# A change to a kernel

A Trainium2 kernel in raw Bass. Each change is traced through the code before it is run; then its result is given, and at the end why.

## The inputs

From the reference program:

~~~python
D_MODEL = 2048
BATCH = 1
SEQ = 256
DEPTH = 1
DEC_BATCH = 8
DEC_SEQ = 16
PAST_LEN = 128
CHUNK = 64
HEAD_DIM = 128
A_HEADS = 8
A_LEFT_CHUNKS = 8
A_WINDOW = A_LEFT_CHUNKS * CHUNK
REL_CLIP = 128
B_HEADS = 8
FOX_QBLOCK = 128
A_WIDTH = A_HEADS * HEAD_DIM
B_WIDTH = B_HEADS * HEAD_DIM
PEER_HEADS = 8
PEER_NKEYS = 128
PEER_EXPERTS = PEER_NKEYS * PEER_NKEYS
PEER_TOPK = 16
PEER_QDIM = 256
PEER_HALF = PEER_QDIM // 2
PEER_TOK_BLOCK = 64
FORGET_BIAS_INIT = 3.0
EPS = 1e-6
IN_SPLITS = (A_WIDTH, A_WIDTH, A_WIDTH, B_WIDTH, B_WIDTH, B_WIDTH, B_HEADS, D_MODEL, D_MODEL)
IN_WIDTH = sum(IN_SPLITS)
ATT_SCALE = HEAD_DIM ** -0.5
kernel_name = "hybrid_stream_chunkband_fox_peer_step"
_drawn_inputs = setup_inputs
def setup_inputs(seed: int = 0) -> dict:
    key = jax.random.key(seed)
    ks = jax.random.split(key, 24)
    nrm = lambda k, shape, scale: jax.random.normal(k, shape, jnp.float32) * scale
    la = min(A_WINDOW, PAST_LEN)
    return {
        "x_prompt": nrm(ks[0], (BATCH, SEQ, D_MODEL), 1.0),
        "x_sample": nrm(ks[1], (DEC_BATCH, DEC_SEQ, D_MODEL), 1.0),
        "cache_a_k": nrm(ks[2], (DEPTH, DEC_BATCH, la, A_HEADS, HEAD_DIM), 1.0),
        "cache_a_v": nrm(ks[3], (DEPTH, DEC_BATCH, la, A_HEADS, HEAD_DIM), 1.0),
        "cache_b_k": nrm(ks[4], (DEPTH, DEC_BATCH, PAST_LEN, B_HEADS, HEAD_DIM), 1.0),
        "cache_b_v": nrm(ks[5], (DEPTH, DEC_BATCH, PAST_LEN, B_HEADS, HEAD_DIM), 1.0),
        "cache_b_lf": jax.nn.log_sigmoid(FORGET_BIAS_INIT + nrm(ks[6], (DEPTH, DEC_BATCH, PAST_LEN, B_HEADS), 1.0)),
        "ln1": 1.0 + nrm(ks[7], (DEPTH, D_MODEL), 0.02),
        "w_in": nrm(ks[8], (DEPTH, D_MODEL, IN_WIDTH), D_MODEL ** -0.5),
        "b_f": FORGET_BIAS_INIT + nrm(ks[9], (DEPTH, B_HEADS), 0.5),
        "qn_a": 1.0 + nrm(ks[10], (DEPTH, HEAD_DIM), 0.02),
        "kn_a": 1.0 + nrm(ks[11], (DEPTH, HEAD_DIM), 0.02),
        "qn_b": 1.0 + nrm(ks[12], (DEPTH, HEAD_DIM), 0.02),
        "kn_b": 1.0 + nrm(ks[13], (DEPTH, HEAD_DIM), 0.02),
        "rel_bias": nrm(ks[14], (DEPTH, A_HEADS, 2 * REL_CLIP + 1), 0.1),
        "w_br_a": nrm(ks[15], (DEPTH, A_WIDTH, D_MODEL), A_WIDTH ** -0.5),
        "w_br_b": nrm(ks[16], (DEPTH, B_WIDTH, D_MODEL), B_WIDTH ** -0.5),
        "w_out": nrm(ks[17], (DEPTH, D_MODEL, D_MODEL), D_MODEL ** -0.5),
        "ln2": 1.0 + nrm(ks[18], (DEPTH, D_MODEL), 0.02),
        "w_pq": nrm(ks[19], (DEPTH, D_MODEL, PEER_HEADS * PEER_QDIM), D_MODEL ** -0.5),
        "sub_keys": nrm(ks[20], (DEPTH, 2, PEER_NKEYS, PEER_HALF), PEER_HALF ** -0.5),
        "peer_u": nrm(ks[21], (DEPTH, PEER_EXPERTS, D_MODEL), D_MODEL ** -0.5),
        "peer_v": nrm(ks[22], (DEPTH, PEER_EXPERTS, D_MODEL), PEER_HEADS ** -0.5),
    }
def setup_inputs(seed=0):
    import zlib
    import numpy as np
    out = dict(_drawn_inputs(seed))
    spreads = {}
    factors = {'ln1': 2.809, 'qn_a': 6.964, 'qn_b': 5.464, 'kn_b': 2.753, 'rel_bias': 3.186, 'ln2': 4.038}
    for name, (base, spread) in spreads.items():
        noise = np.random.default_rng([zlib.crc32(name.encode()), seed]).standard_normal(out[name].shape)
        drawn = base * np.exp(spread * noise) if base else spread * noise
        out[name] = __import__('jax').numpy.asarray(drawn.astype(out[name].dtype))
    for name, factor in factors.items():
        out[name] = (out[name] * factor).astype(out[name].dtype)
    return out
~~~

## The kernel

This version passes the check below. Parts that the changes do not touch are left out, as marked.

~~~python
from contextlib import ExitStack
import concourse.bass as bass
# ... lines 3 to 8 stand in the diff
P = 128
D = 2048
KT = D // P
TT = 3
T = TT * P
CW = 512
HC = CW // P
NCH = D // CW
KP = 4
NP = KT // KP
HEADS = 8
GROUPS = HEADS // HC
WIDTH = HEADS * P
STREAMS = 8
SQ = P // STREAMS
CHUNK = 64
TOPK = 16
PH = 8
SLOTS = PH * TOPK
TURN = 4
TURNS = SLOTS // TURN
IDX = 4
DC = D // 2
QUAD = 4
QUADS = P // QUAD
UBUF = (8, 6)
STEPS = 9
FEW = TOPK // 2
RANK = 2 * P
# ... lines 38 to 43 stand in the diff
OUT_HALVES = (2, 2, 2, 2)
QUERY_HALVES = (2, 2, 0, 0)
HEAD_SLOTS = SLOTS // NCH
CONSTS = 15
EPS = 1e-6
ATT_SCALE = float(P) ** -0.5
MASKED = -1e30
FCOL = 6 * WIDTH
GCOL = FCOL + HEADS
CHUNKS = 6 * GROUPS + 5 * NCH
GATES, OUT, PQ = 6 * GROUPS, 6 * GROUPS + 3 * NCH, 6 * GROUPS + 4 * NCH
class Count:
    def __init__(self, sem, by=1):
        self.sem, self.value, self.by = sem, 0, by
    def inc(self, ins):
        ins.then_inc(self.sem, self.by)
        self.value += self.by
class Place:
    def __init__(self):
        self.halves = 0
    @property
    def turns(self):
        return self.halves // 2
    def first(self, tau):
        return tau == 0
    def next(self, halves):
        steps = [divmod(self.halves + k, 2) for k in range(halves)]
        self.halves += halves
        return steps
class Front:
    def __init__(self, sem, name, tiles, chunk0, streams):
        self.tiles, self.n, self.tokens, self.chunk0, self.streams = tiles, len(tiles), len(tiles) * P, chunk0, streams
        self.v_bank = 1 if streams else 0
        self.blocks = 2 if streams else 3
        self.segments = [(0, 2)] if streams else [(0, 1), (1, 2)]
        self.own = slice(tiles[0], tiles[-1] + 1)
        self.x_loaded = sem(f"x_loaded_{name}")
        self.xT_loaded = sem(f"xT_loaded_{name}")
        self.x_squared = sem(f"x_squared_{name}")
        self.rstd_ready = sem(f"rstd_ready_{name}")
        self.f_done = sem(f"f_done_{name}")
        self.z_each = sem(f"z_each_{name}")
        self.z_ready = sem(f"z_ready_{name}")
        self.z_steps = sem(f"z_steps_{name}")
        self.lf_ready = sem(f"lf_ready_{name}")
        self.xT_scaled = sem(f"xT_scaled_{name}")
        self.proj_read = sem(f"proj_read_{name}")
# ... lines 91 to 123 left out
    def after(self, c, s=NP - 1):
        return NP * (self.chunk0 + c) + s + 1 + NP
class Experts:
    def __init__(self, sem, name, first, turns, urow, vrow):
# ... lines 128 to 130 left out
        self.u_free = sem(f"u_free_{name}")
# ... lines 132 to 135 left out
class Prompt:
    def __init__(self, sem, urow, vrow, dense, ES):
        self.urow, self.vrow, self.dense = urow, vrow, dense
        own = [sem(f"u_loaded{n}_r") for n in range(6)]
        self.u_loaded = own[:2] + ES.u_loaded + ES.v_loaded + own[2:]
        self.u_base = [0] * 2 + [16 * SLOTS // 2] * 2 + [16 * SLOTS // 4] * 4 + [0] * 4
        self.v_loaded = [sem(f"v_loaded{n}_r") for n in range(len(vrow))]
        self.u_free = sem("u_free_r")
# ... lines 144 to 147 left out
        self.pair_placed = sem("pair_placed")
        self.act_turned = sem("act_turned")
        self.act_placed = sem("act_placed")
        self.grid_made = sem("grid_made")
        self.apart = sem("apart")
        self.j_hot = sem("j_hot")
        self.i_hot = sem("i_hot")
        self.a_hot = sem("a_hot")
# ... lines 156 to 160 left out
def build(nc, a):
    with ExitStack() as ctx:
# ... lines 163 to 166 left out
        bigs = sb("bigs", [P, 8 * D])
        bigr = sb("bigr", [P, 9 * D])
        hr = sb("hr", [P, 2 * D])
        yTr = sb("yTr", [P, 2 * D])
        spare = sb("spare", [P, 3 * DC])
        rows = bigs[:, 0:4 * D].rearrange("p (n d) -> p n d", n=4)
        xTs = bigs[:, 4 * D:5 * D].rearrange("p (k n) -> p k n", k=KT)
        yTs = bigs[:, 5 * D:6 * D]
        xn2s = bigs[:, 6 * D:7 * D]
        hs = bigs[:, 7 * D:8 * D]
        wring = bigr[:, 0:4 * D].rearrange("p (a b c) -> p a b c", a=NP, b=KP)
        xTr = bigr[:, 4 * D:6 * D].rearrange("p (k n) -> p k n", k=KT)
        work = bigr[:, 6 * D:9 * D]
        stage = sb("stage", [P, 2, CW])
# ... lines 181 to 205 left out
        eidx_s = sb("eidx_s", [P, SLOTS], U32)
        gates_s = sb("gates_s", [P, SLOTS])
        idxnow = sb("idxnow", [P, IDX, TURN], U32)
        pair = fold[:, 0:4 * P].rearrange("p (t n s) -> p t n s", t=2, n=2)
        pairT = [fold[:, n * P:(n + 2) * P].rearrange("p (n s) -> p n s", n=2) for n in (6, 18)]
        rdots, ractT, gates_r = (fold[:, n * P:(n + 2) * P].rearrange("p (t s) -> p t s", t=2) for n in (8, 12, 14))
        hidx, eidx_r = (fold[:, n * P:(n + 2) * P].bitcast(U32).rearrange("p (t s) -> p t s", t=2) for n in (10, 4))
        iotaP = fold[:, 16 * P:17 * P]
# ... lines 214 to 232 left out
        made = sem("made")
        biasS_loaded = sem("biasS_loaded")
        biasR_loaded = sem("biasR_loaded")
        masksS_ready = sem("masksS_ready")
        masksR_ready = sem("masksR_ready")
        ln2_loaded = sem("ln2_loaded")
        lf_stored = sem("lf_stored")
        ss_ready = sem("ss_ready")
        root_done = sem("root_done")
        cache_loaded = [sem("ck_loaded"), sem("cv_loaded")]
        best_ready = sem("best_ready")
        gate_exp = sem("gate_exp")
        picked = sem("picked")
        y_stored = sem("y_stored")
        dve_order = sem("dve_order")
        sp_turn = sem("sp_turn")
        pool_turn = sem("pool_turn")
        S = Front(sem, "s", (2,), 0, True)
        R = Front(sem, "r", (0, 1), CHUNKS, False)
        def lay(F, xT, att, y, h, mixed, xn2, prob):
            F.xT, F.h = xT, h
            F.yT = y.rearrange("p (s j n) -> p s j n", s=2, j=HEADS)
            w = HC * F.tokens
            F.qT, F.kT = (att[:, i * w:(i + 1) * w].rearrange("p (j n) -> p j n", j=HC) for i in range(2))
            F.v = att[:, 2 * w:3 * w].rearrange("p (t c) -> p t c", t=F.n)
            F.lfb = att[:, 3 * w:4 * w].rearrange("p (t j n) -> p t j n", t=F.n, j=HC)
            F.mT = mixed[:, 0:KT * F.tokens].rearrange("p (k n) -> p k n", k=KT)
            F.gate = mixed[:, KT * F.tokens:KT * F.tokens + 2 * F.n * CW].rearrange("p (s t c) -> p s t c", s=2, t=F.n)
            F.xn2 = xn2
            F.pkeys = y.rearrange("p (t b n) -> p t b n", t=F.n, b=2 * PH)
            F.pqT = normed[:, 0:F.n, :].rearrange("p t c -> p (t c)").rearrange("p (j n) -> p j n", j=HC)
            F.prob, F.probT = (prob[:, i * 6 * P:i * 6 * P + 2 * F.blocks * P].rearrange("p (w n) -> p w n", w=2)
                               for i in range(2))
        lay(S, xTs, hs[:, :], yTs[:, :], hs[:, :].rearrange("p (t d) -> p t d", t=1), work,
            xn2s[:, :].rearrange("p (t d) -> p t d", t=1), pwork)
        lay(R, xTr, hr[:, :], yTr[:, :], hr[:, :].rearrange("p (t d) -> p t d", t=2), work,
            work[:, 0:2 * D].rearrange("p (t d) -> p t d", t=2), pwork)
        ckT = work[:, 0:2 * D].rearrange("p (j b n) -> p j b n", j=HC, b=STREAMS)
        cv = yTr[:, :].rearrange("p (j b n) -> p j b n", j=HC, b=STREAMS)
        biasS = work[:, 2 * D:3 * D].rearrange("p (w h n) -> p w h n", w=2, h=HEADS)
        biasR = work[:, 0:D].rearrange("p (w h n) -> p w h n", w=2, h=HEADS)
        ln2b = spare[:, 0:D]
        S.junk, R.junk = rows[:, 0, :], work[:, 0:D]
        xTs_flat = xTs[:, :, :].rearrange("p k n -> p (k n)")
        xTr_flat = xTr[:, :, :].rearrange("p k n -> p (k n)")
        wflat = wring[:, :, :, :].rearrange("p a b c -> p a (b c)")
        ES = Experts(sem, "s", 2 * SLOTS, TURNS, [rows[:, n, :] for n in (0, 1)],
# ... lines 280 to 295 stand in the diff
        @block.sync
        def _(sp):
            def chunk(n, pieces):
                for s, (w, k0, col) in enumerate(pieces):
                    sp.wait_ge(piece_done, NP * n + s + 1)
                    if not isinstance(n, int):
                        sp.sem_inc(sp_turn, 1)
                    src = w[k0 * P:(k0 + KP) * P, bass.ds(col, CW)].rearrange("(k p) c -> p k c", p=P)
                    sp.dma_start(wring[:, s, :, :], src).then_inc(w_loaded[s], 16)
            def full(w, col):
                return [(w, KP * s, col) for s in range(NP)]
            sp.dma_start(ln1s[:, :], a["ln1"]).then_inc(S.xT_loaded, 16)
            sp.dma_start(xTs[:, :, :], a["xTs"].rearrange("p (k n) -> p k n", k=KT)).then_inc(S.xT_loaded, 16)
            for F in (S, R):
                c0 = F.chunk0
                for G in range(2 * GROUPS):
                    br, g = G // GROUPS, G % GROUPS
                    for c in range(3):
                        chunk(c0 + 3 * G + c, full(a["w_in"], (3 * br + c) * WIDTH + g * CW))
                        if F is S and G == 0 and c == 0:
                            sp.dma_start(S.h, a["x"][2 * P:T, :].rearrange("(t p) d -> p t d", p=P)
                                         ).then_inc(S.x_loaded, 16)
                with sp.Fori(0, NCH) as i:
                    n = i * 3 + (c0 + GATES)
                    chunk(n, full(a["w_in"], GCOL + i * CW))
                    chunk(n + 1, full(a["w_in"], GCOL + D + i * CW))
                    chunk(n + 2, [(a["w_br_a"], 0, i * CW), (a["w_br_a"], KP, i * CW),
                                  (a["w_br_b"], 0, i * CW), (a["w_br_b"], KP, i * CW)])
                sp.wait_ge(F.y_copied, 2 * HEADS)
                sp.wait_ge(F.v_stored, 16 * 2 * GROUPS * F.n)
                sp.dma_start(F.h, a["x"][F.tiles[0] * P:(F.tiles[-1] + 1) * P, :].rearrange("(t p) d -> p t d", p=P)
                             ).then_inc(F.x_again, 16)
                with sp.Fori(0, NCH) as i:
                    chunk(i + (c0 + OUT), full(a["w_out"], i * CW))
                with sp.Fori(0, NCH) as i:
                    chunk(i + (c0 + PQ), full(a["w_pq"], i * CW))
            sp.wait_ge(ES.v_free, len(ES.vrow) + SLOTS)
            sp.dma_start(a["y"][2 * P:T, :], hs[:, :]).then_inc(y_stored, 16)
            for i in range(P):
# ... lines 335 to 342 stand in the diff
            for t in range(2):
                sp.wait_ge(ER.y_summed, 2 * (t + 1))
                sp.wait_ge(ER.v_free, SLOTS * (t + 1))
                sp.dma_start(a["y"][t * P:(t + 1) * P, :], R.h[:, t, :]).then_inc(y_stored, 16)
            sp.wait_ge(y_stored, 16 * TT)
        @block.gpsimd
        def _(pool):
            order = Count(made)
            def link(ins):
                order.inc(ins)
                pool.wait_ge(made, order.value)
            def select(m, keep, base, pattern, rows_by, fill):
                return pool.affine_select(out=m, in_=m, compare_op=keep, fill=fill, base=base, pattern=pattern,
                                          channel_multiplier=rows_by)
            for dst, src in ((bfs[:, :], a["b_f"].partition_broadcast(P)),
                             (wf[:, :, :], a["w_f"].rearrange("p (k h) -> p k h", k=KT)),
                             (clf[:, :, :], a["clf"].rearrange("p (h b) -> p h b", h=HEADS)),
                             (subT[:, :, :], a["subT"].rearrange("p (s n) -> p s n", s=2)),
                             (gains[:, 0, :], a["qn_a"].partition_broadcast(P)),
                             (gains[:, 1, :], a["kn_a"].partition_broadcast(P)),
                             (gains[:, 2, :], a["qn_b"].partition_broadcast(P)),
                             (gains[:, 3, :], a["kn_b"].partition_broadcast(P))):
                pool.dma_start(dst, src).then_inc(small_loaded, 16)
            link(pool.memset(ident[:, :], 0.0))
            link(select(ident[:, :], ALU.not_equal, 0, [[-1, P]], 1, 1.0))
            link(pool.memset(tri[:, :], 1.0))
            link(select(tri[:, :], ALU.is_ge, 0, [[1, P]], -1, 0.0))
            link(pool.memset(stri[:, :], 1.0))
            link(select(stri[:, :], ALU.is_gt, 0, [[-1, P]], 1, 0.0))
            starts, ends = [[-SQ, STREAMS], [0, SQ]], [[SQ, STREAMS], [0, SQ]]
            link(pool.tensor_copy(triB[:, :], tri[:, :]))
            link(select(triB[:, :].rearrange("p (b n) -> p b n", b=STREAMS), ALU.is_ge, 0, starts, 1, 0.0))
            link(pool.tensor_scalar_mul(ntri[:, :], tri[:, :], -1.0))
            link(pool.tensor_scalar_mul(ntriB[:, :], triB[:, :], -1.0))
            link(pool.iota(ranks[:, :], pattern=[[RANK, TOPK + 1]], base=0, channel_multiplier=0))
            link(pool.memset(maskC[:, :], 0.0))
            link(select(maskC[:, :], ALU.is_ge, 0, [[-1, P]], 1, MASKED))
            link(pool.tensor_copy(maskO[:, :], maskC[:, :]))
            link(select(maskO[:, :].rearrange("p (b n) -> p b n", b=STREAMS), ALU.is_gt, SQ, ends, -1, MASKED))
            assert order.value == CONSTS
            pool.wait_ge(piece_done, NP + 3)
            for w, rel in enumerate(("relC", "relD")):
                pool.dma_start(biasS[:, w, :, :], a[rel].rearrange("p (h n) -> p h n", h=HEADS)
                               ).then_inc(biasS_loaded, 16)
            def load_caches(G):
                half = HC * STREAMS * P
                lo = (G % GROUPS) * half
                k, w = (("ckT_a", "cv_a"), ("ckT_b", "cv_b"))[G // GROUPS]
                for sm, dst, src, used in ((cache_loaded[0], ckT, a[k], S.st_done), (cache_loaded[1], cv, a[w], S.y_done)):
                    if G:
                        pool.wait_ge(used, HC * G)
                    elif used is S.y_done:
# ... lines 395 to 417 left out
            pool.iota(iotaP, pattern=[[1, P]], base=0, channel_multiplier=0,
                      allow_small_or_imprecise_dtypes=True).then_inc(ER.grid_made, 1)
# ... lines 420 to 430 left out
            def turn(E, tau, at, first=False):
                if not first:
                    pool.wait_ge(E.u_free, tau * TURN)
                    pool.sem_inc(pool_turn, 1)
                pool.tensor_copy(idxnow[:, at, :], eidx_s[:, bass.ds(tau * TURN, TURN)]).then_inc(E.idx_now, 1)
                pool.wait_ge(E.idx_now, tau + 1)
                NU, NV = len(E.urow), len(E.vrow)
                for s in range(TURN):
                    gather(E, a["peer_u"], E.urow[s % NU], E.u_loaded[s % NU], E.u_free, tau * TURN + s + 1,
                           idxnow[:, at, s:s + 1])
                    if not first:
                        gather_v(E, tau - 1, (at - 1) % IDX, s)
            def gather_v(E, tau, at, s):
                NV = len(E.vrow)
                gather(E, a["peer_v"], E.vrow[s % NV], E.v_loaded[s % NV], E.v_free, tau * TURN + s + 1,
                       idxnow[:, at, s:s + 1])
            pool.wait_ge(picked, 1)
            turn(ES, 0, 0, first=True)
            for tau in range(1, IDX):
                turn(ES, tau, tau)
            pool.wait_ge(picked, NCH)
            with pool.Fori(1, ES.turns // IDX) as m:
                for q in range(IDX):
                    turn(ES, m * IDX + q, q)
            for s in range(TURN):
                gather_v(ES, ES.turns - 1, IDX - 1, s)
            for k in range(2 * SLOTS):
                t, s = divmod(k, SLOTS)
# ... lines 459 to 461 left out
                if 2 <= k < 4:
                    pool.wait_ge(ES.u_free, SLOTS + k - 1)
                elif 4 <= k < UBUF[0]:
                    pool.wait_ge(ES.v_free, SLOTS + k - 3)
                elif t and u >= UBUF[0] and s < UBUF[1]:
                    pool.wait_ge(piece_done, R.after(PQ + NCH - 1, s - 2))
                elif k >= UBUF[0]:
                    pool.wait_ge(ER.u_free, last_dot(u, k) + 1)
# ... lines 470 to 473 left out
            for k in range(2 * SLOTS):
                t, s = divmod(k, SLOTS)
                if k >= VBUF:
                    pool.wait_ge(ER.v_free, k - VBUF + 1)
                elif k == VBUF - 1:
                    pool.wait_ge(ER.u_free, last_dot(1) + 1)
# ... lines 480 to 486 left out
        def _(pe):
# ... lines 488 to 510 left out
            def group(F, G, fill):
# ... lines 512 to 549 left out
                def scores(j):
# ... lines 551 to 570 left out
                    elif last is None:
# ... lines 572 to 631 left out
            def front(F):
# ... lines 633 to 643 left out
                def gates_and_branches(i, filled=False):
# ... lines 645 to 657 left out
                    for t in range(n):
                        pe.wait_ge(F.mixed, i * n + t + 1)
                        pe.wait_ge(F.m_placed, i * n + t + 1)
                        for j in range(HC):
                            last = pe.transpose(ps[:, 6 + t % 2, j * P:(j + 1) * P], stage[:, t, j * P:(j + 1) * P],
# ... lines 663 to 668 left out
                def turn_h(i):
                    for t in range(n):
# ... lines 671 to 674 left out
                        for j in range(HC):
                            last = pe.transpose(ps[:, 6 + u % 2, j * P:(j + 1) * P], stage[:, t, j * P:(j + 1) * P],
# ... lines 677 to 695 left out
                def turn_pq(i):
                    turn_tiles(F, n * i, F.pq_read, F.pq_turned, F.pq_placed, lambda t: stage[:, t, :])
# ... lines 698 to 720 left out
            def scatter(t):
                for q in range(QUADS):
                    g = QUADS * t + q
                    b = g % 2
                    pe.wait_ge(ER.i_hot, g + 1)
                    pe.wait_ge(ER.a_hot, g + 1)
                    if g >= 2:
                        pe.wait_ge(ER.g_placed, g - 1)
                    for n in range(QUAD):
                        last = mm(ps[:, 4 + b, n * P:(n + 1) * P], hot_a[t][:, b, n, :], hot_i[:, b, n, :],
                                  start=(n == 0), stop=True, **sk)
                    last.then_inc(ER.g_done, 1)
            def dense():
                pe.wait_ge(ER.g_placed, 2 * QUADS)
# ... lines 735 to 750 left out
        def _(act):
# ... lines 752 to 756 left out
            def expert_gelu(E, tau):
                act.wait_ge(E.u_free, tau * TURN + (TURN + len(E.urow)))
# ... lines 759 to 771 left out
            def log_sigmoid(F):
                z, w = lfw[:, 0, F.own, :], lfw[:, 1, F.own, :]
                act.wait_ge(F.z_ready, 1)
                act.activation(w, z, ACT.Abs).then_inc(F.z_steps, 1)
                act.wait_ge(F.z_steps, 1)
                act.activation(w, w, ACT.Exp, scale=-1.0).then_inc(F.z_steps, 1)
                act.wait_ge(F.z_steps, 2)
                act.activation(w, w, ACT.Ln, bias=1.0).then_inc(F.z_steps, 1)
            def front(F, experts):
# ... lines 781 to 783 left out
                def place(u0, dst, turned, placed):
                    for t in range(n):
                        act.wait_ge(turned, u0 + t + 1)
                        act.activation(dst[:, :, t * P:(t + 1) * P], blocks(6 + (u0 + t) % 2), ACT.Copy
                                       ).then_inc(placed, 1)
                def scale(t):
                    return rstd[:, 0, t0 + t:t0 + t + 1]
                for G in range(2 * GROUPS):
                    H0, br, cols = HC * G, "ab"[G // GROUPS], slice((G % GROUPS) * CW, (G % GROUPS + 1) * CW)
                    for c in range(2):
                        act.wait_ge(piece_done, F.after(3 * G + c))
                        for t in range(n):
# ... lines 796 to 798 left out
                            act.activation(stage[:, t, :], ps[:, 2 * c + t, :], ACT.Copy, scale=scale(t)
# ... lines 800 to 810 left out
                    for t in range(n):
                        act.activation(F.v[:, t, :], ps[:, F.v_bank + t, :], ACT.Copy, scale=scale(t)).then_inc(F.proj_read, 1)
# ... lines 813 to 825 left out
                    def copy_cached(j):
                        if F.streams:
                            act.wait_ge(F.st_done, H0 + j + 1)
                            act.activation(cst[:, j % 2, :], ps[:, 3, 0:P], ACT.Copy).then_inc(F.st_copied, 1)
                    def exps(j):
                        act.wait_ge(F.max_ready, H0 + j + 1)
                        for w, (m, k) in enumerate(F.segments):
                            x = F.prob[:, j % 2, m * P:(m + k) * P]
                            last = act.activation(x, x, ACT.Exp, bias=nmax[:, j % 2, w:w + 1],
                                                  accum_out=rowsum[:, j % 2, w:w + 1])
                        last.then_inc(F.exp_done, 1)
                    def copy_probs(j):
                        act.wait_ge(F.pt_done, H0 + j + 1)
                        act.activation(F.probT[:, j % 2, :], ps[:, 6, 0:F.blocks * P], ACT.Copy
                                       ).then_inc(F.pt_copied, 1)
                    def copy_y(j):
                        H = H0 + j
                        act.wait_ge(F.y_done, H + 1)
                        act.activation(F.yT[:, H // HEADS, H % HEADS, :], ps[:, 7, 0:F.tokens], ACT.Copy
# ... lines 845 to 862 left out
                for i in range(NCH):
                    for s in range(2):
                        act.wait_ge(piece_done, i * (3 * NP) + F.after(GATES + s))
                        act.wait_ge(F.mix_read, i * (2 * n) + n * (s + 1))
                        for t in range(n):
                            act.activation(F.gate[:, s, t, :], ps[:, 2 * s + t, :], ACT.Sigmoid, scale=scale(t)
# ... lines 869 to 871 left out
                    for t in range(n):
                        act.wait_ge(F.m_turned, i * n + t + 1)
                        act.activation(F.mT[:, bass.ds(i * HC, HC), t * P:(t + 1) * P], blocks(6 + t % 2), ACT.Copy
                                       ).then_inc(F.m_placed, 1)
                    experts(PASS_HALVES[i][2])
                def place_h(i):
                    for t in range(n):
                        u = n * i + t
                        act.wait_ge(F.n_turned, u + 1)
                        act.activation(F.xT[:, i * HC:(i + 1) * HC, t * P:(t + 1) * P], blocks(6 + u % 2), ACT.Copy
# ... lines 882 to 894 left out
                def place_query(i):
                    for t in range(n):
# ... lines 897 to 900 left out
                        act.activation(F.pqT[:, :, t * P:(t + 1) * P], blocks(6 + u % 2), ACT.Copy
                                       ).then_inc(F.pq_placed, 1)
                def read_keys(i):
                    for t in range(n):
                        u = n * i + t
                        act.wait_ge(F.key_done, u + 1)
                        act.activation(F.pkeys[:, t, i * HC:(i + 1) * HC, :], blocks(4 + u % 2), ACT.Copy
                                       ).then_inc(F.key_read, 1)
                act.wait_ge(F.k_stored, 16 * 2 * GROUPS * n)
                for i in range(NCH):
                    act.wait_ge(piece_done, F.after(PQ + i))
                    for t in range(n):
                        if i:
                            act.wait_ge(F.pq_turned, n * (i - 1) + t + 1)
                        act.wait_ge(F.rstd_ready, 2)
                        act.activation(stage[:, t, :], ps[:, 2 * (i % 2) + t, :], ACT.Copy,
                                       scale=rstd[:, 1, t0 + t:t0 + t + 1]).then_inc(F.pq_read, 1)
                    if i == 0:
                        experts(OUT_HALVES[NCH - 1])
                    place_query(i)
                    experts(QUERY_HALVES[i])
                    read_keys(i)
            def gate_exps(k):
                t = (2, 0, 1)[k]
                act.wait_ge(best_ready, k + 1)
                act.activation(gates[t], gates[t], ACT.Exp).then_inc(gate_exp, 1)
            prepare(S)
            front(S, lambda *_: None)
            gate_exps(0)
            def stream_turns(halves):
                for tau, half in streams_place.next(halves):
                    if half:
                        expert_gelu(ES, tau)
            streams_place = Place()
            stream_turns(sum(PICK_HALVES))
            front(R, stream_turns)
            gate_exps(1)
            def place_pair(t):
                act.wait_ge(ER.pair_turned, t + 1)
                act.activation(pairT[t], ps[:, 6, 2 * t * P:(2 * t + 2) * P].rearrange("p (n t) -> p n t", n=2),
                               ACT.Copy).then_inc(ER.pair_placed, 1)
            def distances(q):
                b = q % 2
                if q >= 2:
                    act.wait_ge(ER.a_hot, q - 1)
                    act.wait_ge(ER.g_done, q - 1)
                for w, hot in ((1, hot_j), (0, hot_i)):
                    for n in range(QUAD):
                        last = act.activation(hot[:, b, n, :], iotaP, ACT.Abs, scale=-1.0,
                                              bias=pairT[0][:, w, q * QUAD + n:q * QUAD + n + 1])
                last.then_inc(ER.apart, 1)
            def hots(q):
                b = q % 2
                act.wait_ge(ER.apart, q + 1)
                act.activation(hot_j[:, b, :, :], hot_j[:, b, :, :], ACT.Relu, scale=-1.0, bias=1.0
                               ).then_inc(ER.j_hot, 1)
                act.activation(hot_i[:, b, :, :], hot_i[:, b, :, :], ACT.Relu, scale=-1.0, bias=1.0
                               ).then_inc(ER.i_hot, 1)
            def scaled(t, q):
                g = QUADS * t + q
# ... lines 961 to 970 stand in the diff
                act.wait_ge(ER.act_turned, t + 1)
                act.activation(ractT[:, t, :], ps[:, 7, t * P:(t + 1) * P], ACT.Copy).then_inc(ER.act_placed, 1)
                act.wait_ge(ER.act_placed, t + 1)
            def place_table(t, q):
                g = QUADS * t + q
                act.wait_ge(ER.g_done, g + 1)
                act.activation(table[t][:, :, q * QUAD:(q + 1) * QUAD],
                               ps[:, 4 + g % 2, :].rearrange("p (t i) -> p i t", t=QUAD), ACT.Copy
                               ).then_inc(ER.g_placed, 1)
            place_pair(0)
            prompt_gelu(0)
            act.wait_ge(y_stored, 16)
            act.wait_ge(ER.pair_placed, 1)
            act.wait_ge(ER.grid_made, 1)
            distances(0)
            hots(0)
            scaled(0, 0)
            for q in range(QUADS):
                if q + 1 < QUADS:
                    distances(q + 1)
                    hots(q + 1)
                    scaled(0, q + 1)
# ... lines 993 to 998 stand in the diff
                if q + 1 < QUADS:
                    scaled(1, q + 1)
                place_table(1, q)
        @block.vector
        def _(dve):
            order, roots = Count(dve_order), Count(root_done)
            def step(ins):
                order.inc(ins)
            def settle():
                dve.wait_ge(dve_order, order.value)
            def link(ins):
                step(ins)
                settle()
            def root(dst, src, work_, width):
                link(dve.tensor_scalar(src, src, 1.0 / width, EPS, ALU.mult, ALU.add))
                dve.reciprocal(dst, src).then_inc(ss_ready, 1)
                roots.value += 1
                dve.wait_ge(root_done, roots.value)
                link(dve.tensor_tensor(work_, dst, dst, ALU.mult))
                link(dve.tensor_tensor(work_, work_, src, ALU.mult))
                link(dve.tensor_scalar(work_, work_, -0.5, 1.5, ALU.mult, ALU.add))
                link(dve.tensor_tensor(dst, dst, work_, ALU.mult))
            dve.sem_inc(S.mix_read, 2 * S.n)
            dve.sem_inc(R.mix_read, 2 * R.n)
            def prepare(F):
                dve.wait_ge(F.xT_loaded, 32 if F is S else 16)
                for k in range(KT):
                    last = dve.tensor_scalar(F.xT[:, k, :], F.xT[:, k, :], ln1s[:, k:k + 1], None, ALU.mult)
                last.then_inc(F.xT_scaled, 1)
                if F is S:
                    dve.wait_ge(small_loaded, 16 * 8)
                    for c in (0, 2):
                        link(dve.tensor_scalar(gains[:, c, :], gains[:, c, :], ATT_SCALE, None, ALU.mult))
                dve.wait_ge(F.x_squared, F.n)
                root(rstd[:, 0, F.own], ssq[:, 0, F.own], nwork[:, F.own], D)
                dve.sem_inc(F.rstd_ready, 1)
            def forget_gate(F):
                dve.wait_ge(F.f_done, 1)
                for t in F.tiles:
                    dve.scalar_tensor_tensor(lfw[:, 0, t, :], ps[:, 5, t * HEADS:(t + 1) * HEADS],
                                             rstd[:, 0, t:t + 1], bfs[:, :], ALU.mult, ALU.add).then_inc(F.z_each, 1)
                dve.wait_ge(F.z_each, F.n)
                dve.sem_inc(F.z_ready, 1)
                dve.wait_ge(F.z_steps, 3)
                dve.scalar_tensor_tensor(lf[:, F.own, :], lfw[:, 0, F.own, :], 0.0, lfw[:, 1, F.own, :], ALU.min,
                                         ALU.subtract).then_inc(F.lf_ready, 1)
            def front(F, experts, between=None):
                n, t0 = F.n, F.tiles[0]
                for G in range(2 * GROUPS):
                    br, g, H0 = G // GROUPS, G % GROUPS, HC * G
                    for c in range(2):
                        for t in range(n):
# ... lines 1051 to 1053 left out
                            elif G:
                                dve.wait_ge(F.turned, 2 * n * G - n + t + 1)
                                dve.wait_ge(F.k_stored, 16 * n * G)
                            elif F is R:
                                dve.wait_ge(S.key_done, NCH)
                            link(dve.tensor_tensor(normed[:, t, :], stage[:, t, :], stage[:, t, :], ALU.mult))
# ... lines 1060 to 1062 left out
                        for t in range(n):
                            for j in range(HC):
                                blk = slice(j * P, (j + 1) * P)
                                last = dve.scalar_tensor_tensor(normed[:, t, blk], stage[:, t, blk],
# ... lines 1067 to 1083 left out
                    def bias(j):
# ... lines 1085 to 1094 left out
                        elif not br:
# ... lines 1096 to 1098 left out
                        elif F.streams:
# ... lines 1100 to 1123 left out
                    bias(0)
                    bias(1)
# ... lines 1126 to 1128 left out
                    bias(2)
                    norm(2)
                    experts(HALVES[G][3])
                    bias(3)
# ... lines 1133 to 1136 left out
                for i in range(NCH):
# ... lines 1138 to 1145 left out
                    for t in range(n):
                        dve.wait_ge(F.prod_ready, i * (2 * n) + 2 * n)
                        dve.wait_ge(F.m_placed, i * n + t + 1)
                        dve.tensor_tensor(stage[:, t, :], F.gate[:, 0, t, :], F.gate[:, 1, t, :], ALU.add
# ... lines 1150 to 1153 left out
                for i in range(NCH):
# ... lines 1155 to 1160 left out
                    for t in range(n):
# ... lines 1162 to 1164 left out
                        dve.tensor_tensor(stage[:, t, :], F.h[:, t, cols], ln2b[:, cols], ALU.mult).then_inc(F.h_ready, 1)
# ... lines 1166 to 1168 left out
                root(rstd[:, 1, t0:t0 + n], ssq[:, 1, t0:t0 + n], nwork[:, t0:t0 + n], D)
# ... lines 1170 to 1189 left out
            def pick(F, k, scratch, parts):
# ... lines 1191 to 1220 left out
                def places(i):
                    def run():
# ... lines 1223 to 1236 left out
                        step(dve.tensor_scalar(upper[:, slots], cij[:, 0, slots], float(RANK), float(FEW * RANK), ALU.is_equal,
# ... lines 1238 to 1250 left out
                def lookup(i, half):
                    def run():
                        slots = slice(ph * i * TOPK, ph * (i + 1) * TOPK)
                        n, width = ph * TOPK, TOPK + 1 - half
                        apart = room[:, 0:n * width]
                        link(dve.tensor_tensor(apart.rearrange("p (h k i) -> p h k i", h=ph, k=TOPK),
# ... lines 1257 to 1260 left out
                        link(dve.tensor_reduce(found, apart.rearrange("p (s i) -> p s i", i=width), AX, ALU.min))
# ... lines 1262 to 1297 left out
            def expert_turn(E, tau, xn, h, first=False, slots=range(TURN), between=None):
# ... lines 1299 to 1301 left out
                for s in slots:
                    u, per = s % NU, TURN // NU
                    dve.wait_ge(E.u_loaded[u], tau * (16 * per) + 16 * (s // NU + 1))
                    dve.scalar_tensor_tensor(E.urow[u], E.urow[u], 1.0, xn, ALU.mult, ALU.mult,
                                             accum_out=dots[:, s:s + 1]).then_inc(E.u_free, 1)
                    if not first:
                        add_row(E, tau, s, h)
                    if between:
                        between(3)
            def last_rows(E, tau, h, between):
                expert_acts(E, tau)
                for s in range(TURN):
                    add_row(E, tau, s, h)
                    between(2)
            prepare(S)
            front(S, lambda *_: None)
            dve.wait_ge(made, CONSTS)
            streams_place = Place()
            def stream_turns(halves, between=None):
                for tau, half in streams_place.next(halves):
                    expert_turn(ES, tau, S.xn2[:, 0, :], S.h[:, 0, :], first=streams_place.first(tau),
                                slots=range(half * TURN // 2, (half + 1) * TURN // 2), between=between)
            NU, NV = len(ES.urow), len(ES.vrow)
            dve.sem_inc(ES.u_free, NU)
            dve.sem_inc(ES.v_free, NV // 2)
            stages = pick(S, 0, work[:, D:D + DC], NCH)
            for i in range(NCH):
                for _ in range(STEPS):
                    stages.pop(0)()
                stream_turns(PICK_HALVES[i])
            stages.pop()()
            dve.sem_inc(ES.v_free, NV - NV // 2)
            stages = pick(R, 1, spare[:, D:D + DC], NCH)
            def pick_steps(count):
                for _ in range(count):
                    stages.pop(0)()
            front(R, stream_turns, pick_steps)
            assert TURNS == streams_place.turns
            last_rows(ES, TURNS, S.h[:, 0, :], pick_steps)
            finish_first = stages.pop()
            def dot(k):
                t, s = divmod(k, SLOTS)
                u = ring(k)
                dve.wait_ge(ER.u_loaded[u], landed(k))
                dve.scalar_tensor_tensor(ER.urow[u], ER.urow[u], 1.0, R.xn2[:, t, :], ALU.mult, ALU.mult,
                                         accum_out=rdots[:, t, s:s + 1]).then_inc(ER.u_free, 1)
            def prompt_acts(t):
                dve.wait_ge(ER.gelu_done, t + 1)
                dve.tensor_tensor(gates[t], rdots[:, t, :], gates[t], ALU.mult).then_inc(ER.acts_ready, 1)
            def hots(q):
                g = QUADS + q
                b = g % 2
# ... lines 1354 to 1362 stand in the diff
                v = k % VBUF
                h = R.h[:, t, DC:D]
                dve.wait_ge(ER.v_loaded[v], 16 * (k // VBUF + 1))
                if k:
                    dve.wait_ge(ER.v_free, k)
                dve.scalar_tensor_tensor(h, ER.vrow[v], gates[t][:, s:s + 1], h, ALU.mult, ALU.add
                                         ).then_inc(ER.v_free, 1)
            stages += pick(R, 2, spare[:, D:D + DC], NCH)
            for k in range(2 * SLOTS):
                dot(k)
# ... lines 1373 to 1389 stand in the diff
            dve.wait_ge(ER.d_done, P)
            for t in range(2):
                for c in range(2):
                    ht = R.h[:, t, c * CW:(c + 1) * CW]
                    dve.tensor_tensor(ht, ps[:, 2 * t + c, :], ht, ALU.add).then_inc(ER.y_summed, 1)
def kernel(x_prompt, x_sample, cache_a_k, cache_a_v, cache_b_k, cache_b_v, cache_b_lf, ln1, w_in, b_f,
           qn_a, kn_a, qn_b, kn_b, rel_bias, w_br_a, w_br_b, w_out, ln2, w_pq, sub_keys, peer_u, peer_v):
    import numpy as np
    import concourse.bacc as bacc
    from concourse.bass_utils import run_bass_kernel_spmd
    def tidy(z):
        return np.ascontiguousarray(z)
    x = np.concatenate([np.asarray(x_prompt)[0], np.asarray(x_sample).reshape(P, D)], axis=0)
    w_in0 = np.asarray(w_in)[0]
    table = np.asarray(rel_bias)[0]
    q, k = np.arange(P)[:, None], np.arange(P)[None, :]
    def spread(distance):
        return tidy(table[:, np.clip(distance, -P, P) + P].transpose(1, 0, 2).reshape(P, HEADS * P))
    def turned(z):
        return tidy(z.T.reshape(KT, P, -1).transpose(1, 0, 2).reshape(P, -1))
    def keys(c):
        return tidy(np.asarray(c)[0].transpose(3, 2, 0, 1).reshape(P, HEADS * STREAMS * P))
    def values(c):
        return tidy(np.asarray(c)[0].transpose(1, 2, 0, 3).reshape(P, HEADS * STREAMS * P))
    ins = {
        "x": x,
        "xTr": turned(x[:2 * P]), "xTs": turned(x[2 * P:]),
        "ln1": tidy(np.asarray(ln1)[0].reshape(KT, P).T),
        "ln2": tidy(np.asarray(ln2)[0]),
        "b_f": tidy(np.asarray(b_f)[0]),
        "w_f": tidy(w_in0[:, FCOL:GCOL].reshape(KT, P, HEADS).transpose(1, 0, 2).reshape(P, KT * HEADS)),
        "w_in": w_in0,
        "clf": tidy(np.asarray(cache_b_lf)[0].transpose(1, 2, 0).reshape(P, HEADS * STREAMS)),
        "subT": tidy(np.asarray(sub_keys)[0].transpose(2, 0, 1).reshape(P, 2 * P)),
        "qn_a": np.asarray(qn_a)[0], "kn_a": np.asarray(kn_a)[0],
        "qn_b": np.asarray(qn_b)[0], "kn_b": np.asarray(kn_b)[0],
        "relD": spread(q - k), "relL": spread(P + q - k), "relC": spread(P + q % SQ - k),
        "ckT_a": keys(cache_a_k), "ckT_b": keys(cache_b_k),
        "cv_a": values(cache_a_v), "cv_b": values(cache_b_v),
        "w_br_a": np.asarray(w_br_a)[0], "w_br_b": np.asarray(w_br_b)[0],
        "w_out": np.asarray(w_out)[0], "w_pq": np.asarray(w_pq)[0],
        "peer_u": np.asarray(peer_u)[0], "peer_v": np.asarray(peer_v)[0],
    }
    outs = {"y": (T, D), "k_a": (T, WIDTH), "v_a": (T, WIDTH), "k_b": (T, WIDTH), "v_b": (T, WIDTH), "lf": (T, HEADS)}
    nc = bacc.Bacc("TRN2", target_bir_lowering=False, num_devices=1)
    arrays, aps = {}, {}
# ... lines 1436 to 1443 left out
    S = TT * P - P
# ... lines 1445 to 1449 left out
    return (got["y"][:S].reshape(1, S, D), got["y"][S:].reshape(STREAMS, SQ, D),
# ... lines 1451 to 1453 left out
~~~

## The check

Each version is built for the chip and then run in the instruction-level simulator with its race detector on. The run must end, and the outputs must be finite and agree with the reference within bounds. A version can fail by a data race, a semaphore race, a deadlock, NaN or inf, wrong values, a read of memory that it has not written, or a refusal by the build. The simulator fills memory that was never written with NaN and refuses most reads of bytes that still belong to an earlier tile.

## Change 1, to the kernel above

~~~diff
--- before.py
+++ after.py
@@ -3,6 +3,7 @@
 from concourse import mybir
 F32 = mybir.dt.float32
 U32 = mybir.dt.uint32
+U8 = mybir.dt.uint8
 ALU = mybir.AluOpType
 ACT = mybir.ActivationFunctionType
 AX = mybir.AxisListType.X
@@ -38,6 +39,7 @@
 CANDS = TOPK + (TOPK - 1) * FEW
 VBUF = 5
 VD = 4
+EARLY = 16
 HALVES = ((2, 1, 2, 1, 1), (1, 1, 2, 1, 1), (1, 1, 2, 1, 1), (1, 2, 2, 1, 0))
 PICK_HALVES = (0, 1, 1, 0)
 PASS_HALVES = ((1, 1, 2), (4, 1, 2), (4, 1, 2), (4, 1, 2))
@@ -280,16 +282,20 @@
                      [rows[:, 2, :], rows[:, 3, :], xTs_flat, yTs[:, :]])
         ER = Prompt(sem, [spare[:, 0:D], work[:, 2 * D:3 * D]] + ES.urow + ES.vrow + [wflat[:, n, :] for n in range(NP)],
                     [yTr[:, n * DC:(n + 1) * DC] for n in range(4)] + [work[:, 2 * D + DC:3 * D]],
-                    [spare[:, n * DC:(n + 1) * DC] for n in range(3)] + [work[:, 2 * D:2 * D + DC]], ES)
+                    [spare[:, n * DC:(n + 1) * DC] for n in range(2)] + [work[:, 2 * D:2 * D + DC], spare[:, 2 * DC:]], ES)
         table = [bigs[:, :].rearrange("p (i t) -> p i t", t=P), bigr[:, 0:8 * D].rearrange("p (i t) -> p i t", t=P)]
         hot_j = stage[:, :, :].rearrange("p b (q n) -> p b q n", q=QUAD)
         hot_i = normed[:, :, :].rearrange("p b (q n) -> p b q n", q=QUAD)
+        early_j = [at.bitcast(U8).rearrange("p (b q n) -> p b q n", q=QUAD, n=P)[:, b, :, :]
+                   for at in (stage[:, :, :].rearrange("p b c -> p (b c)"), spare[:, 2 * DC:]) for b in range(EARLY // 2)]
         hot_a = [at[:, 0:2 * CW].rearrange("p (b q n) -> p b q n", b=2, q=QUAD) for at in (xTr_flat, pwork)]
         def ring(k):
             t, n = divmod(k, SLOTS)
             return n % UBUF[0] if t == 0 else (0, 1, 8, 9, 10, 11)[n % UBUF[1]]
         def landed(k):
             return ER.u_base[ring(k)] + 16 * sum(ring(m) == ring(k) for m in range(k + 1))
+        def j_slot(q):
+            return early_j[q if q < EARLY else q % (EARLY // 2)]
         def last_dot(u, end=2 * SLOTS):
             return max(m for m in range(end) if ring(m) == u)
         block = ctx.enter_context(nc.Block())
@@ -335,8 +341,10 @@
                 b = i % VD
                 if i == 0:
                     sp.wait_ge(ER.u_free, last_dot(0) + 1)
+                elif i == 2:
+                    sp.wait_ge(ER.u_free, last_dot(1) + 1)
                 elif i == 3:
-                    sp.wait_ge(ER.u_free, last_dot(1) + 1)
+                    sp.wait_ge(ER.a_hot, QUADS + EARLY)
                 elif i >= VD:
                     sp.wait_ge(ER.d_done, i - VD + 1)
                 sp.dma_start(ER.dense[b], a["peer_v"][i * P:(i + 1) * P, 0:DC]).then_inc(ER.d_loaded[b], 16)
@@ -961,10 +969,22 @@
                 act.wait_ge(ER.j_hot, g + 1)
                 if t:
                     act.wait_ge(ER.g_done, g - 1)
+                hot = j_slot(q) if t else hot_j[:, g % 2, :, :]
                 for n in range(QUAD):
-                    last = act.activation(hot_a[t][:, g % 2, n, :], hot_j[:, g % 2, n, :], ACT.Copy,
+                    last = act.activation(hot_a[t][:, g % 2, n, :], hot[:, n, :], ACT.Copy,
                                           scale=ractT[:, t, q * QUAD + n:q * QUAD + n + 1])
                 last.then_inc(ER.a_hot, 1)
+            def early_distances(q):
+                if q >= 2:
+                    act.wait_ge(ER.j_hot, QUADS + q - 1)
+                for n in range(QUAD):
+                    last = act.activation(hot_i[:, q % 2, n, :], iotaP, ACT.Abs, scale=-1.0,
+                                          bias=pairT[1][:, 1, q * QUAD + n:q * QUAD + n + 1])
+                last.then_inc(ER.apart, 1)
+            def early_hot(q):
+                act.wait_ge(ER.apart, QUADS + q + 1)
+                act.activation(early_j[q], hot_i[:, q % 2, :, :], ACT.Relu, scale=-1.0, bias=1.0
+                               ).then_inc(ER.j_hot, 1)
             def prompt_gelu(t):
                 act.wait_ge(ER.u_free, SLOTS * (t + 1))
                 act.activation(rdots[:, t, :], rdots[:, t, :], ACT.Gelu).then_inc(ER.gelu_done, 1)
@@ -993,6 +1013,12 @@
                 place_table(0, q)
             gate_exps(2)
             place_pair(1)
+            act.wait_ge(ER.pair_placed, 2)
+            early_distances(0)
+            for q in range(EARLY):
+                if q + 1 < EARLY:
+                    early_distances(q + 1)
+                early_hot(q)
             prompt_gelu(1)
             scaled(1, 0)
             for q in range(QUADS):
@@ -1354,9 +1380,10 @@
                 grid = iotaP[:, :].unsqueeze(1).to_broadcast([P, QUAD, P])
                 def column(n):
                     return pairT[1][:, n, q * QUAD:(q + 1) * QUAD].unsqueeze(2).to_broadcast([P, QUAD, P])
-                dve.wait_ge(ER.a_hot, g - 1)
+                if q >= EARLY:
+                    dve.wait_ge(ER.a_hot, g - (EARLY if q < EARLY + EARLY // 2 else EARLY // 2) + 1)
+                    dve.tensor_tensor(j_slot(q), column(1), grid, ALU.is_equal).then_inc(ER.j_hot, 1)
                 dve.wait_ge(ER.g_done, g - 1)
-                dve.tensor_tensor(hot_j[:, b, :, :], column(1), grid, ALU.is_equal).then_inc(ER.j_hot, 1)
                 dve.tensor_tensor(hot_i[:, b, :, :], column(0), grid, ALU.is_equal).then_inc(ER.i_hot, 1)
             def add_half(k):
                 t, s = divmod(k, SLOTS)
@@ -1373,17 +1400,21 @@
                 if k == SLOTS + 1:
                     finish_first()
                     prompt_acts(0)
+                if k == 2 * SLOTS - UBUF[1]:
+                    dve.wait_ge(ER.pair_placed, 2)
+                    dve.wait_ge(ER.grid_made, 1)
+                    dve.wait_ge(ER.j_hot, QUADS + EARLY)
+                    dve.wait_ge(ER.i_hot, QUADS)
+                    for q in range(2):
+                        hots(q)
                 if k % 3 == 2 and len(stages) > 1:
                     stages.pop(0)()
             for stage_ in stages:
                 stage_()
             prompt_acts(1)
-            dve.wait_ge(ER.pair_placed, 2)
-            dve.wait_ge(ER.grid_made, 1)
-            dve.wait_ge(ER.j_hot, QUADS)
-            dve.wait_ge(ER.i_hot, QUADS)
             for q in range(QUADS):
-                hots(q)
+                if q >= 2:
+                    hots(q)
                 add_half(q)
             for k in range(QUADS, 2 * SLOTS):
                 add_half(k)
~~~

### Trace

1. Hunks in order.
- `U8` is a new dtype name, and `EARLY = 16`.
- `ER.dense` is reordered: slots 0 and 1 are `spare` thirds 0 and 1, slot 2 is `work[:, 2D:2D+DC]`, slot 3 is `spare[:, 2*DC:]`.
- `early_j` is 16 byte-typed views over `stage` and the last `spare` third. `j_slot` is added.
- SP: dense row i==2 waits for `last_dot(1)`, and i==3 for `a_hot`.
- ACT: `scaled(1, q)` reads `j_slot(q)`. `early_distances` and `early_hot` are added, with 16 rounds run after `place_pair(1)`.
- DVE `hots`: the first 16 j masks are skipped, later ones have new `a_hot` waits.
- DVE loop: `hots(0)` and `hots(1)` move to k == 250, and their four waits move with them.

2. Geometry. A mask is QUAD*P = 512 elements, so 512 bytes as U8. `stage` has 2*512*4 = 4096 bytes per partition, giving b = 0..7. `spare[:, 2*DC:]` has 1024 fp32 = 4096 bytes, again eight. So `early_j[0..7]` lies in `stage` and `early_j[8..15]` in the third `spare` part. Each view is [P, 4, 128], as `hot_i[:, b]` and the DVE grid are. Nothing new is allocated. The bitcast changes element size on a contiguous row, 1024 to 4096 elements. Every operand is in SBUF, where a 1-byte dtype may start anywhere, so the narrow-write rule for PSUM does not apply.

3. Values. `relu(1 - |j - iota|)` on whole numbers is 0 or 1, and `is_equal` gives 0 or 1. Both are exact in U8, and the ACT copy with `scale=ractT` reads them back as 0 or 1. `early_distances` uses `pairT[1][:, 1, ...]`, the same j column as `column(1)`, at q*4+n. The mask is unchanged.

4. Early rounds on ACT, by hand. From t=0, `apart`=32, `j_hot`=32 and `i_hot`=32. ed(0) makes `apart` 33, and ed(1) makes it 34. eh(0) waits for 33 and makes `j_hot` 33. ed(2) waits for `j_hot` >= 33, which is eh(0) finished with `hot_i[0]`. A middle trip: ed(9) waits for 40, set by eh(7), same half. Last: ed(15) waits for 46, set by eh(13), and eh(15) waits for `apart` 48 and makes `j_hot` 48. Each wait names an instruction already issued, so nothing circles here.

5. May ed(0) and ed(1) overwrite `hot_i` while PE still reads it? `place_table(0, 31)` waited for `g_done` >= 32, so both halves are free. May eh(0..7) overwrite `stage` while `scaled(0, 31)` reads `hot_j`? PE's g=31 waited for `a_hot` >= 32 before that `g_done`, so the reads completed. The question is settled by a semaphore chain, not only by ACT queue order.

6. `early_j[8..15]` shares memory with `pick(R, 2, spare[:, D:D+DC], NCH)`, since D = 2*DC. Is a pick stage still using that scratch? ACT first passes `gate_exps(2)` (`best_ready` >= 3) and `place_pair(1)` (`pair_turned` >= 2). The pair block holds indices for all 128 slots, so its transpose must follow every `lookup` stage. The producer's increment is in left-out lines. The trip count alone does not show it: one stage pops at each k%3==2, 42 by k=127, and ACT is past `prompt_gelu(0)`, so past dot 127.

7. One stage remains, run after the k loop by `for stage_ in stages`. Does it touch the scratch? Its lines are left out. In the earlier version dense row 2 went to this same third, gated only by dot 254 (`last_dot(0)+1` = 255). The final stage runs after dot 255, unordered with that DMA, and no race was reported. A final stage using the scratch would have raced there. Also `finish_first` runs at k=129 after R,2 stages have overwritten the shared scratch, so it keeps nothing in it. This is an inference from printed waits.

8. The DVE stop at k == 250: could it block ACT from reaching `j_hot` 48? ACT needs scatter(0), which needs `prompt_acts(0)` (k=129), and `best_ready` 3 from an earlier stage. `table[0]` covers `bigs`, whose ring slots 2..7 serve only t=0. The t=1 ring is (0,1,8,9,10,11), so the memory of `table[0]` needs no dot after 127. `prompt_gelu(1)`, which needs 256 dots, comes after the early rounds. The remaining risk is that `pair_turned` 2 depends on the last stage or a later dot. PE's lines are left out. The pair data are indices, and the gathers of t=1 already need those indices before dot 250, while the last stage follows `gate_exp`. No printed line makes a cycle.

9. The gathers at that stop: rows 250..255 refill rings 8, 9, 10, 11, 0, 1, last used by dots 244..249. They have been freed, so Pool is not held either.

10. `hots(0)`: g=32, `g_done` >= 31, and `j_hot` >= 48 says that eh(14) and eh(15) no longer read `hot_i`. It makes `i_hot` 33. `hots(1)` waits for `g_done` 32 and makes 34. `hots(2)`, after `prompt_acts(1)`, waits for 33, which needs `scaled(1, 0)` and so `acts_ready` 2, already issued. No cycle. The dropped `a_hot` wait guarded only the j buffer; `hot_i` in t=1 is read by PE, covered by `g_done`.

11. `j_hot` now has two sources: ACT supplies 1..48 and DVE 49..64. DVE's first comes after its wait for 48. `scaled(1, q)` waits for 33+q, so q=15 needs 48 from ACT and q=16 needs 49 from DVE. No wait can be met by the wrong increment. For `i_hot`, DVE waits for 32 first.

12. Slot reuse. q=16 writes slot 0 after `a_hot` >= 33, so after `scaled(1, 0)`. q=23 writes slot 7 after 40, the reader `scaled(1, 7)`. q=24 writes slot 0 after 32+24-8+1 = 49, the reader `scaled(1, 16)`. q=31 writes slot 7 after 56, the reader `scaled(1, 23)`. Every value is exact. Only `stage` is reused, never `spare`.

13. Dense ring. Rows 0 and 1 fill `spare[:, 0:D]`, which is urow 0, free after dot 254 (wait 255). Row 2 fills the first half of urow 1, after dot 255 (wait 256). `vrow[4]` is the other half, disjoint, and this part begins at 8D of `bigr`, past `table[1]`. Row 3 waits for `a_hot` >= 48, so `scaled(1, 15)` has read `early_j[15]`. Rows from 4 wait for `d_done`. Does the row-3 wait stall what `a_hot` 48 needs? `scaled(1, 15)` needs `g_done` 46, and scatter uses no dense load; the stream store is earlier on SP. It is met.

14. Weighing. The masks, counts and reuse waits agree on the first, middle and last trips. The riskiest new access is the ACT write of `early_j[8..15]` over the pick scratch; `act.wait_ge(ER.pair_turned, t + 1)` in `place_pair(1)` closes it, with the printed dense-row history covering the final stage. Next are the k == 250 stop, which depends on unseen PE order, and the builder's acceptance of the size-changing bitcast. The forecast is that the version passes.

Verdict before the run: it passes the check (chance of passing: 83 in 100).

### Result

The version passed the check. It also gave the right result on a Trainium2 chip.

## Why change 1 passed

A near version failed with a data race:

~~~text
RaceCondition: Single-core race (core 0)
WRITE(spare) without proper synchronization with prior op WRITE(spare) that updates d_loaded3 to 16, but this WRITE only waited on d_loaded3 >= 0. The prior op is SDMA packets on HWDGE queue of SP (qSPDynamicHW) engines 0,1,2,3,4,5,6,7,8,9,10,11,12,13,14,15 (#265 on engine 0).
Prior Instruction I-691 :  SP DMACopy wait:S[a_hot]>=48 out=[dt.float32@spare_set+2048:[[3072, 128], [1, 1024]]] in=[dt.float32@in_peer_v_set+786432:[[2048, 128], [1, 1024]]] queue=qSPDynamicHW mode=Copy oob_is_err=True cce_op=AluOpType.bypass single_packet=False ant_dge_precooked=True  update:S[d_loaded3]+=16
[cut]
~~~

From that version to this one:

~~~diff
--- before.py
+++ after.py
@@ -295,4 +295,6 @@
         def landed(k):
             return ER.u_base[ring(k)] + 16 * sum(ring(m) == ring(k) for m in range(k + 1))
+        def j_slot(q):
+            return early_j[q if q < EARLY else q % (EARLY // 2)]
         def last_dot(u, end=2 * SLOTS):
             return max(m for m in range(end) if ring(m) == u)
@@ -968,5 +970,5 @@
                 if t:
                     act.wait_ge(ER.g_done, g - 1)
-                hot = early_j[q % EARLY] if t else hot_j[:, g % 2, :, :]
+                hot = j_slot(q) if t else hot_j[:, g % 2, :, :]
                 for n in range(QUAD):
                     last = act.activation(hot_a[t][:, g % 2, n, :], hot[:, n, :], ACT.Copy,
@@ -1380,6 +1382,6 @@
                     return pairT[1][:, n, q * QUAD:(q + 1) * QUAD].unsqueeze(2).to_broadcast([P, QUAD, P])
                 if q >= EARLY:
-                    dve.wait_ge(ER.a_hot, g - EARLY + 1)
-                    dve.tensor_tensor(early_j[q % EARLY], column(1), grid, ALU.is_equal).then_inc(ER.j_hot, 1)
+                    dve.wait_ge(ER.a_hot, g - (EARLY if q < EARLY + EARLY // 2 else EARLY // 2) + 1)
+                    dve.tensor_tensor(j_slot(q), column(1), grid, ALU.is_equal).then_inc(ER.j_hot, 1)
                 dve.wait_ge(ER.g_done, g - 1)
                 dve.tensor_tensor(hot_i[:, b, :, :], column(0), grid, ALU.is_equal).then_inc(ER.i_hot, 1)
~~~

Dense slot 3 and `early_j[8..15]` are the same bytes, `spare[:, 2 * DC:]`. SP loads dense row 3 there after `a_hot` >= 48, when `scaled(1, 15)` has read the last early mask. From then on the mask code must not touch that third. `j_slot` ensures it: masks 16 to 31 use `q % (EARLY // 2)`, so slots 0 to 7, all in `stage`. The reuse waits match: mask 24 (g = 56) waits for `a_hot` >= 49, set by its slot's reader `scaled(1, 16)`; mask 31 waits for 56, set by `scaled(1, 23)`.

The near version wrote `early_j[q % EARLY]`. Masks 24 to 31 then returned to `early_j[8..15]`, with mask 24 waiting only for `a_hot` >= 41. That protects the old mask's reader, but nothing orders the write with the DMA. The message names that DMA, I-691: `a_hot` >= 48, `spare` offset 2048, source offset 786432 = 3 * 128 * 2048, row 3, raising `d_loaded3` to 16. The second write is cut off; it is likely the Vector `tensor_tensor` for mask 24, the first to return there.

The deciding rule comes from the message: a write that follows a DMA's write over the same bytes must be ordered after the DMA's completion. The layout comes from the code.

The trace in hindsight. The forecast was right. Steps 12 and 13 decided it: late masks reuse only `stage`, and row 3 enters the last third after `a_hot` >= 48. The recounted waits 33, 40, 49 and 56 hold, as do 46 and 48. Step 14 ranked the pick scratch as riskiest, while the near version broke on the dense row against late masks, which step 12 had closed. Steps 6, 7 and 8 rested on left-out pick and PE lines; the pass settles, for the simulator, the doubts about the final stage, the stop at k == 250 and the size-changing bitcast.

To carry over. When a temporary ring borrows a buffer that a later DMA will fill, list every index the ring takes after the DMA's gate, not only the last reader before it. A wait that protects the ring's own reuse does not order its writes with that DMA.
